# A change to a kernel

A Trainium2 kernel in raw Bass. Each change is traced through the code before it is run; then its result is given, and at the end why.

## The inputs

From the reference program:

~~~python
D_MODEL = 1024
BATCH = 1
SEQ = 512
DEPTH = 2
DEC_BATCH = 8
DEC_SEQ = 1
PAST_LEN = 2048
PAGE_SIZE = 128
N_A_LAYERS = DEPTH // 2
N_B_LAYERS = DEPTH - N_A_LAYERS
D_FF = 2816
HG_HEADS = 8
HG_DK = D_MODEL // HG_HEADS
HG_DV = D_MODEL // HG_HEADS
HG_CHUNK = 64
MLA_HEADS = 8
QK_NOPE = 128
QK_ROPE = 64
V_HEAD = 128
KV_RANK = 256
Q_RANK = 384
ROPE_THETA = 10000.0
Q_BLOCK = 128
EPS = 1e-6
SM_SCALE = (QK_NOPE + QK_ROPE) ** -0.5
kernel_name = 'hgrn2_mla_yoco_macaron_step'
_drawn_inputs = setup_inputs
def setup_inputs(seed: int = 0) -> dict:
    key = jax.random.key(seed)
    ks = iter(jax.random.split(key, 40))
    D = D_MODEL
    n_pages = PAST_LEN // PAGE_SIZE
    n_pool = (DEC_BATCH * n_pages * 5) // 4
    def nrm(shape, scale):
        return scale * jax.random.normal(next(ks), shape, jnp.float32)
    def gain(shape):
        return 1.0 + nrm(shape, 0.02)
    page_table = jax.random.permutation(next(ks), n_pool)[: DEC_BATCH * n_pages]
    page_table = page_table.reshape(DEC_BATCH, n_pages).astype(jnp.int32)
    return {
        'x_prompt': nrm((BATCH, SEQ, D), 1.0),
        'x_sample': nrm((DEC_BATCH, DEC_SEQ, D), 1.0),
        'c_prompt': nrm((BATCH, D), 1.0),
        'c_sample': nrm((DEC_BATCH, D), 1.0),
        'state_hgrn': nrm((N_A_LAYERS, DEC_BATCH, HG_HEADS, HG_DK, HG_DV), 0.5),
        'cache_ckv': nrm((n_pool, PAGE_SIZE, KV_RANK), 1.0),
        'cache_krope': nrm((n_pool, PAGE_SIZE, QK_ROPE), 1.0),
        'page_table': page_table,
        'w_ada': nrm((DEPTH, D, 9 * D), 0.5 * D ** -0.5),
        'b_ada': nrm((DEPTH, 9 * D), 0.02),
        'g_norm': gain((DEPTH, 3, D)),
        'w_ffn_gu': nrm((DEPTH, 2, D, 2 * D_FF), D ** -0.5),
        'w_ffn_down': nrm((DEPTH, 2, D_FF, D), D_FF ** -0.5),
        'hg_w_in': nrm((N_A_LAYERS, D, 4 * D), D ** -0.5),
        'hg_lb': nrm((N_A_LAYERS + 1, D), 0.5),
        'hg_g_out': gain((N_A_LAYERS, D)),
        'hg_w_out': nrm((N_A_LAYERS, D, D), D ** -0.5),
        'kv_w_ada': nrm((D, 2 * D), 0.5 * D ** -0.5),
        'kv_b_ada': nrm((2 * D,), 0.02),
        'kv_g_norm': gain((D,)),
        'kv_w_down': nrm((D, KV_RANK + QK_ROPE), D ** -0.5),
        'kv_g_latent': gain((KV_RANK,)),
        'kv_w_uk': nrm((KV_RANK, MLA_HEADS, QK_NOPE), KV_RANK ** -0.5),
        'kv_w_uv': nrm((KV_RANK, MLA_HEADS, V_HEAD), KV_RANK ** -0.5),
        'q_w_down': nrm((N_B_LAYERS, D, Q_RANK), D ** -0.5),
        'q_g_norm': gain((N_B_LAYERS, Q_RANK)),
        'q_w_up': nrm((N_B_LAYERS, Q_RANK, MLA_HEADS, QK_NOPE + QK_ROPE), Q_RANK ** -0.5),
        'attn_w_out': nrm((N_B_LAYERS, MLA_HEADS * V_HEAD, D), (MLA_HEADS * V_HEAD) ** -0.5),
        'g_final': gain((D,)),
    }
def setup_inputs(seed=0):
    import zlib
    import numpy as np
    out = dict(_drawn_inputs(seed))
    spreads = {}
    factors = {'cache_ckv': 5.157,
     'cache_krope': 8.0,
     'g_norm': 3.114,
     'hg_g_out': 8.0,
     'kv_g_norm': 8.438,
     'kv_g_latent': 8.012,
     'q_g_norm': 8.0,
     'g_final': 2.732,
     'kv_b_ada': 2.759}
    for name, (base, spread) in spreads.items():
        noise = np.random.default_rng([zlib.crc32(name.encode()), seed]).standard_normal(out[name].shape)
        drawn = base * np.exp(spread * noise) if base else spread * noise
        out[name] = __import__('jax').numpy.asarray(drawn.astype(out[name].dtype))
    for name, factor in factors.items():
        out[name] = (out[name] * factor).astype(out[name].dtype)
    return out
~~~

## The kernel

This version passes the check below. Parts that the changes do not touch are left out, as marked.

~~~python
from contextlib import ExitStack, contextmanager
import concourse.bass as bass
from concourse import mybir
F32 = mybir.dt.float32
F32R = mybir.dt.float32r
U32 = mybir.dt.uint32
I32 = mybir.dt.int32
ALU = mybir.AluOpType
ACT = mybir.ActivationFunctionType
AX_X = mybir.AxisListType.X
P = 128
D = 1024
KD = D // P
NP = 512
NS = 8
NT = NP + NS
# ... lines 17 to 41 left out
ADA_S = KD // ADA_K
ADA_W = 256
CG = 4
GW = P // CG
C_L0, C_KV, C_L1 = 0, 72, 88
NMOD = 160
# ... lines 48 to 50 left out
K_ID, K_ROT, K_CAUS, K_COMB, K_NEW, K_END = 0, 128, 256, 384, 400, 464
# ... lines 52 to 67 left out
class Tally:
    def __init__(self):
        self.n, self.per, self.i = {}, {}, None
    def add(self, key, by=1):
        self.n[key] = self.n.get(key, 0) + by
    def at(self, key, extra=0, times=1):
        v = self.n.get(key, 0) * times + extra
        if self.i is not None and self.per.get(key, 0):
            return self.i * (self.per[key] * times) + v
        return v
    def words(self, k):
        passes = range(self.count if self.i is not None else 1)
        assert len({STREAM[k + n * self.per.get("split", 0)] for n in passes}) == 1, k
        return STREAM[k]
    @contextmanager
    def loop(self, eng, count, per):
        before = dict(self.n)
        with eng.Fori(0, count) as i:
            self.i, self.per, self.count = i, per, count
            yield i
        self.i = None
        for k in list(self.n):
            step = self.n[k] - before.get(k, 0)
            assert step == per.get(k, 0), (k, step, per.get(k, 0))
            self.n[k] = before.get(k, 0) + count * step
        self.per = {}
def hgrn_events(slab, normed=True):
    t = lambda a, n: [("tiles", a, n)]
    g = lambda kind, j=0: [(kind, j, 0)]
    ada = lambda j: g("ada", slab + j)
    norm = lambda kind: g(kind) if normed else []
    comb = g("comb") if slab == ADA_S - 2 else []
# ... lines 100 to 106 stand in the diff
    g = lambda kind, j=0: [(kind, j, 0)]
# ... lines 108 to 114 stand in the diff
    return [("fresh", 0, 16), ("finish", 0, 0), ("ada", 0, 0), ("ada", 1, 0), ("finish", 1, 0), ("tiles", 16, 16),
            ("ada", 2, 0), ("ada", 3, 0), ("comb", 0, 0), ("finish", 3, 0)]
def build(nc, a, y_prompt, y_sample, st_prompt, st_sample, ckv_prompt, kr_prompt, ckv_sample, kr_sample):
    ctx = ExitStack()
    with ctx:
        at = [(nc.sbuf_base + 63) // 64 * 64]
        def place(name, shape, dt=F32, where=None):
            words = 1
# ... lines 123 to 128 left out
        def group(first, *parts):
            out, off = [], first
# ... lines 131 to 149 left out
        bias = place("bias", [P, NMOD])
# ... lines 151 to 153 left out
        scz = place("scz", [P, KD, GW])
        cst = place("cst", [P, K_COMB])
        ident = cst[:, K_ID:K_ID + P]
# ... lines 157 to 159 left out
        ones = place("ones", [P, P])
        eps = place("eps", [P, 1])
# ... lines 162 to 205 left out
        (og, gg, qs, fg, kk, vv), e3 = group(
            ar, ("og", [P, H, NT], F32), ("gg", [P, H, NT], F32), ("qs", [P, 2, NT], F32), ("fg", [P, 2, NT], F32),
            ("kk", [P, 2, NT], F32), ("vv", [P, 2, NT], F32))
        (sgs, s1), e19 = group(scr, ("sgs", [P, 2, NT], F32), ("s1", [P, NT], F32))
        sgx, s2 = sgs[:, 0, :], sgs[:, 1, :]
# ... lines 211 to 214 left out
        (ss,), e5 = group(lat, ("ss", [P, 2, NS, P], F32))
        (kvo, st), e6 = group(e5, ("kvo", [P, 4, P], F32), ("st", [P, 4, P], F32))
# ... lines 217 to 315 left out
        att_read = [sem(f"att_bank_read{j}") for j in range(2)]
        level_ready = sem("level_operands_ready")
# ... lines 318 to 401 left out
        def _(sp):
            T = Tally()
            def slot(loads):
# ... lines 405 to 408 left out
                for dst, src in loads(raw[r][:]):
                    sp.dma_start(dst, src).then_inc(landed[r], LAND // len(loads(raw[r][:])))
# ... lines 411 to 423 left out
            def ada(view, col, s):
# ... lines 425 to 511 left out
        def _(pool):
# ... lines 513 to 534 left out
            def head_out(h, q):
                pool.wait_ge(st_done, T.at("head", 1))
                pool.nop(nofuse=True)
                pool.dma_start(st_p_v[bass.ds(h, 1)].rearrange("a k v -> (a k) v"), st[:, 3, :]).then_inc(st_out, 16)
                pool.wait_ge(ss_done, T.at("head", 3, 2))
# ... lines 540 to 542 left out
                pool.wait_ge(st_out, T.at("head", 16, 16))
                pool.sem_inc(st_free, 1)
                pool.wait_ge(ss_out[q], T.at(f"head{q}", 16, 16))
                pool.wait_ge(outs_read, T.at("head", 1))
# ... lines 547 to 587 left out
        def _(pe):
            T = Tally()
            def split():
# ... lines 591 to 612 left out
            def ada(slab):
# ... lines 614 to 618 left out
                if slab == 0 and (T.n.get("ada", 0) or T.i is not None):
                    pe.wait_ge(rows_copied, T.at("ada"))
                w = raw[k0 % RAW][:].rearrange("p (k n) -> p k n", k=ADA_K)
                for kk in range(ADA_K):
                    k = ADA_K * slab + kk
                    for g in range(CG):
                        mm = pe.matmul(ps[g * GW:(g + 1) * GW, 6, 0:ADA_W], scz[:, k, :],
                                       w[:, kk, g * ADA_W:(g + 1) * ADA_W], start=(k == 0), stop=(k == KD - 1),
                                       tile_position=(0, g * GW))
# ... lines 628 to 631 left out
            def ada_comb():
                pe.wait_ge(rows_copied, T.at("ada"))
                if T.n.get("comb", 0) or T.i is not None:
                    pe.wait_ge(mods_added, T.at("comb"))
# ... lines 636 to 648 left out
            def x_squares():
                pe.wait_ge(xsq_added, T.at("xn", KD - 1, KD - 1))
                pe.wait_ge(xsq_done, T.at("xn", KD, KD))
                for t in (1, 0):
                    c = slice(t * HT, (t + 1) * HT)
                    pe.matmul(pair[2][:, t, :], ones[:], rstd[:, c], start=True, stop=False)
                    pe.matmul(pair[2][:, t, :], ones[:], sq[:, (KD - 1) % 2, c], start=False, stop=True).then_inc(x_stats, 1)
# ... lines 656 to 792 left out
            def hgrn_step(events, q, first):
                def att():
                    b = T.n.get("att", 0) % 2
                    pe.wait_ge(att_read[b], T.at(f"att{b}", 1))
                    T.add("att")
                    T.add(f"att{b}")
                    return ps[:, 4 + b, :], att_done[b]
                for kind, j, n in events:
                    if kind == "fresh":
                        split()
# ... lines 803 to 807 left out
                    elif kind == "tiles":
                        for idx in range(j, j + n):
                            c, k = divmod(idx, KD)
                            hi, lo = slabs(KD, 2 * P)
                            if k == 0:
                                if c == 0:
                                    split()
                                    if not first:
                                        pe.wait_ge(i_read, T.at("proj"))
                                elif c == 1:
                                    if not first:
                                        pe.wait_ge(g_read, T.at("proj"))
                                elif c == 2:
                                    split()
                                    pe.wait_ge(q_read, T.at("proj", 1))
                                else:
                                    pe.wait_ge(f_read, T.at("proj", 1))
# ... lines 825 to 827 left out
                            if k == 7:
# ... lines 829 to 831 left out
                                if c == 3:
                                    T.add("proj")
                    elif kind == "first_out":
                        for idx in range(j, j + n):
                            c, k = divmod(idx, 4)
                            if idx == 0:
                                pe.wait_ge(i_read, T.at("proj"))
                                pe.wait_ge(head_hi, 4)
                            if idx == 4:
                                pe.wait_ge(g_read, T.at("proj"))
# ... lines 842 to 844 left out
                    elif kind == "ada":
                        ada(j)
                    elif kind == "comb":
                        ada_comb()
                    elif kind == "stat":
                        pe.wait_ge(head_sq, T.at("ns", 1))
                        out, done = att()
                        pe.matmul(out, ones[:], s1[:, 0:NP], start=True, stop=True).then_inc(done, 1)
                        T.add("ns")
                    elif kind == "stats":
                        out, done = att()
                        pe.matmul(out[:, 0:NS], ones[:], s1[:, NP:NT], start=True, stop=True).then_inc(done, 1)
                    elif kind == "vt":
                        out, done = att()
                        pe.wait_ge(v_ready, T.at("head", 1))
                        pe.wait_ge(fk_done, T.at("head", 1))
                        pe.wait_ge(q_ready, T.at("head", 1))
                        for c in range(4):
                            mm = pe.transpose(out[:, c * P:(c + 1) * P], vv[:, q, c * P:(c + 1) * P], ident)
                        mm.then_inc(done, 1)
                    elif kind == "level":
                        if j:
                            pe.wait_ge(level_ready, T.at("level", j))
                        out, done = att()
                        for c in range(4):
                            s = slice(c * P, (c + 1) * P)
                            mm = pe.matmul(later(out[:, s], j), kk[:, q, s], later(qs[:, q, s], j), start=True, stop=True)
                        mm.then_inc(done, 1)
                    elif kind == "outer":
                        out, done = att()
                        for b in range(4):
                            v = vv[:, q, NP + 4 * j + b:NP + 4 * j + b + 1].broadcast_to([P, P])
                            mm = pe.matmul(out[:, b * P:(b + 1) * P], v, ident, start=True, stop=True)
                        mm.then_inc(done, 1)
                    elif kind == "kt":
                        pe.wait_ge(level_ready, T.at("level", 8))
                        T.add("level", 8)
                        out, done = att()
                        for c in range(4):
                            mm = pe.transpose(out[:, c * P:(c + 1) * P], kk[:, q, c * P:(c + 1) * P], ident)
# ... lines 885 to 892 stand in the diff
                    elif kind == "out":
                        out, done = att()
                        for c in range(4):
                            s = slice(c * P, (c + 1) * P)
                            if c == 1:
                                pe.wait_ge(st_done, T.at("head", 1))
                            mm = pe.matmul(out[:, s], vn[:, c, :], attn[:, s], start=True, stop=(c == 0))
                            if c:
                                mm = pe.matmul(out[:, s], st[:, c - 1, :], qs[:, q, s], start=False, stop=True)
                        mm.then_inc(done, 1)
# ... lines 903 to 913 stand in the diff
            pe.wait_ge(s_c, 16 * 3)
            for c in range(KD):
                mm = pe.transpose(ps[:, 4, c * SEQS:(c + 1) * SEQS], cr[:, c * P:(c + 1) * P], ident[0:SEQS, 0:SEQS])
            mm.then_inc(start_t, 1)
            pe.wait_ge(s_xin, 16 * 5)
            for c in range(KD):
                if c >= 4:
                    pe.wait_ge(x_placed, c - 3)
                for t in range(4):
                    mm = pe.transpose(ps[:, c % 4, t * P:(t + 1) * P], xr[:, t, c * P:(c + 1) * P], ident)
                mm.then_inc(x_t, 1)
            pe.wait_ge(start_c, 1)
            for c in range(KD):
                mm = pe.transpose(ps[:, 4, 128 + c * NS:128 + (c + 1) * NS], xs[:, c * P:(c + 1) * P], ident[0:NS, 0:NS])
            mm.then_inc(x_t, 1)
            for s in range(ADA_S):
                ada(s)
            pe.wait_ge(s_in, 16 * 10)
            pe.transpose(ps[:, 5, 0:NVEC], vrow[:], ident[0:NVEC, 0:NVEC])
            pe.transpose(ps[:, 5, 128:128 + C_L1], brow0[:], ident[0:C_L1, 0:C_L1])
            pe.transpose(ps[:, 5, 256:256 + NMOD - C_L1], brow1[:], ident[0:NMOD - C_L1, 0:NMOD - C_L1]
                         ).then_inc(start_t, 1)
            ada_comb()
            for s in range(ADA_S):
                ada(s)
            ada_comb()
            pe.wait_ge(x_placed, KD + 1)
# ... lines 941 to 947 stand in the diff
                    hgrn_step(hgrn_events(2 * q), q, False)
            hgrn_step(last_events(), 1, False)
            second_out()
            ffn(0, 1, hn_hi, hn_lo, hidden_a)
            hi, lo = slabs(KD, 256)
            split()
            pe.wait_ge(x_upd, T.at("res", 1))
# ... lines 955 to 959 left out
            split()
# ... lines 961 to 964 left out
            def latent_rows(t):
# ... lines 966 to 969 left out
                for r in range(RK):
                    pe.transpose(o[:, r * P:(r + 1) * P], z[:, r, s], ident)
                pe.transpose(o[:, KV:KV + ROPE], kr2[0:ROPE, s], ident[0:ROPE, 0:ROPE]).then_inc(nat_t, 1)
# ... lines 973 to 990 left out
            for s, n in ((0, 2), (1, 1)):
                hi, lo = slabs(KD, 256 if s == 0 else P)
                split()
# ... lines 994 to 1002 left out
            def queries(hp):
                hi, lo = slabs(QK, 384)
                split()
# ... lines 1006 to 1023 left out
            def keys(hp):
                hi, lo = slabs(RK, 256)
                split()
                b = T.n.get("att", 0) % 2
                pe.wait_ge(att_read[b], T.at(f"att{b}", 1))
# ... lines 1029 to 1048 left out
            def head_values(hp):
                hi, lo = slabs(RK, 256)
                split()
# ... lines 1052 to 1064 left out
            def sample_queries(hp):
                b = T.n["att"] % 2
                pe.wait_ge(att_read[b], T.at(f"att{b}", 1))
# ... lines 1068 to 1078 left out
            for hp in range(4):
# ... lines 1080 to 1089 left out
                for u in range(len(units) + 3):
                    if u == 2 and hp:
                        head_values(hp)
                    if u < 8:
# ... lines 1094 to 1096 left out
                        pe.wait_ge(att_read[b], T.at(f"att{b}", 1))
# ... lines 1098 to 1133 left out
            def turn(b, g):
# ... lines 1135 to 1149 left out
            def scores(b):
# ... lines 1151 to 1155 left out
                for step in range(4):
                    for g in range(CG):
# ... lines 1158 to 1163 left out
                        mm = pe.matmul(o, qpad[:, b % 2, step, :], k, start=(step == 0), stop=(step == 3),
                                       tile_position=(0, g * GW))
# ... lines 1166 to 1175 left out
            def values(b):
                pe.wait_ge(pts_copied, b + 1)
                for c in range(4):
                    for g in range(CG):
                        p = 4 * g + c
                        mm = pe.matmul(ps[g * GW:(g + 1) * GW, 7, 0:KV], pts[:, c, g * GW:(g + 1) * GW],
                                       pg[b % 3][:, p * KV:(p + 1) * KV], start=(c == 0), stop=(c == 3),
                                       tile_position=(0, g * GW))
# ... lines 1184 to 1199 left out
            pe.transpose(ps[0:NS, 3, 2 * P:2 * P + GW], snew[:], ident[0:GW, 0:GW]).then_inc(part_t, 1)
            pe.wait_ge(wts_made, 1)
            pe.transpose(ps[:, 2, 0:NS], den[:].rearrange("s g h -> s (g h)"), ident[0:NS, 0:NS]).then_inc(wts_t, 1)
# ... lines 1203 to 1249 left out
        def _(act):
            T = Tally()
            def split_hi():
# ... lines 1253 to 1256 left out
                if n:
# ... lines 1258 to 1262 left out
                    act.activation(w_hi[:, r, 0:n], raw[r][:, 0:n], ACT.Copy).then_inc(hi_done, 1)
                T.add("split")
            def ada(slab):
                split_hi()
                if slab == ADA_S - 1:
                    act.wait_ge(slot_used, T.at("slot", 1))
                    if T.n.get("ada", 0) or T.i is not None:
                        act.wait_ge(comb_done, T.at("ada"))
                    act.activation(rows[:], ps[:, 6, 0:ADA_W], ACT.Copy).then_inc(rows_copied, 1)
                    T.add("ada")
                T.add("slot")
            def squares(n, source, out):
                for c in range(n):
                    src = source(c)
                    if c >= 2:
                        act.wait_ge(stats_done, T.at("sq", c - 1))
                    act.activation(out[:, c % 2, :], src, ACT.Square).then_inc(sq_done, 1)
                T.add("sq", n)
            def take_root(n, out, dst):
                act.wait_ge(stats_done, T.at("sq"))
                act.activation(two(dst), pair[out], ACT.Sqrt, scale=1.0 / (n * P), bias=eps[:, 0:1]).then_inc(root_done, 1)
# ... lines 1284 to 1291 left out
            def x_root_of():
                act.wait_ge(x_stats, T.at("xn", 1, 2))
                act.activation(root8[:], ps[:, 5, NP - HT:HT], ACT.Sqrt, scale=1.0 / D, bias=eps[:, 0:1]).then_inc(x_root_s, 1)
                act.wait_ge(x_stats, T.at("xn", 2, 2))
                act.activation(two(root[:]), pair[2], ACT.Sqrt, scale=1.0 / D, bias=eps[:, 0:1]).then_inc(x_root, 1)
                T.add("xn")
            def scaled(c, xh):
                if c == 0:
                    act.wait_ge(amod_done, T.at("norm", 1))
                    T.add("norm")
                act.activation(xh[:, c, 0:NP], x[:, c, 0:NP], ACT.Copy, scale=amod[:, c, 0:1]).then_inc(aff_done, 1)
            def hidden(root=False):
# ... lines 1304 to 1308 left out
                act.activation(sg[:, b, :], sg[:, b, :], ACT.Silu, bias=bcol[:, b:b + 1]).then_inc(silu_done, 1)
                T.add("up")
                T.add("slot")
            def ffn(l, j, xh=None, stats=True, beside=None):
                for half, mn in ((0, MFA), (1, MFB)):
# ... lines 1314 to 1322 left out
                    for c in range(KD):
                        split_hi()
                        T.add("slot")
                        if half and c % 2:
                            for n in (c - 1, c):
# ... lines 1328 to 1330 left out
                                else:
                                    act.activation(yt[:, n, :], x[:, n, :], ACT.Copy, scale=vec[:, V_FINAL + n:V_FINAL + n + 1]
# ... lines 1333 to 1350 left out
            def hgrn_step(events, q, h):
                def att():
                    b = T.n.get("att", 0) % 2
                    T.add("att")
                    T.add(f"att{b}")
                    return ps[:, 4 + b, :], att_done[b], T.at(f"att{b}"), att_read[b]
                for kind, j, n in events:
                    if kind in ("tiles", "fresh"):
                        if j in (0, LATE) or n == 16:
                            split_hi()
                        for c in range(4):
                            if not j < 8 * (c + 1) <= j + n:
                                continue
                            if c == 0:
                                if kind == "fresh":
                                    x_root_of()
                                act.wait_ge(q_read, T.at("proj", 1))
                                act.activation(sgx, qs[:, 1 - q, :], ACT.Sigmoid, bias=bcol[:, 0:1]).then_inc(act_part, 1)
                            elif c == 1:
                                act.wait_ge(f_read, T.at("proj", 1))
                                act.activation(s2, s1[:], ACT.Sigmoid, scale=-1.0, bias=bcol[:, 2:3])
                                act.activation(s1[:], s1[:], ACT.Sigmoid, bias=bcol[:, 1:2]).then_inc(f_sig, 1)
                                T.add("slot")
                            elif c == 2:
                                act.wait_ge(i_read, T.at("proj", 1))
                                act.activation(vv[:, 1 - q, :], vv[:, 1 - q, :], ACT.Identity, bias=bcol[:, 3:4]
# ... lines 1377 to 1379 left out
                    elif kind == "finish" and j == 3:
                        act.wait_ge(g_read, T.at("proj", 1))
                        act.wait_ge(q_ready, T.at("proj", 1))
                        act.nop(nofuse=True)
                        hn = 0 if h is None else h + 1
                        act.activation(sgx.unsqueeze(1), gg[:, bass.ds(hn, 1), :], ACT.Sigmoid, bias=bcol[:, 4:5]
                                       ).then_inc(act_part, 1)
                        T.add("proj")
# ... lines 1388 to 1394 left out
                    elif kind == "ada":
                        ada(j)
                    elif kind == "square":
                        act.wait_ge(fk_done, T.at("proj", 0 if j else 1))
                        if j == 2:
                            act.wait_ge(head_hi, H - 1)
                            for b in range(2):
                                act.wait_ge(att_read[b], T.at(f"att{b}", 1))
                        act.nop(nofuse=True)
                        act.activation(s1[:].unsqueeze(1), og[:, bass.ds(h if j == 2 else h - 1, 1), :], ACT.Square
                                       ).then_inc(head_sq, 1)
                        T.add("ns")
                    elif kind == "stat":
                        src, done, count, read = att()
                        act.wait_ge(done, count)
                        act.activation(s2[:, 0:NP], src, ACT.Sqrt, scale=1.0 / P, bias=eps[:, 0:1]).then_inc(read, 1)
                        b0 = (T.n["att"] - 1) % 2
                        act.wait_ge(read, T.at(f"att{b0}", 1))
                        act.sem_inc(head_root, 1)
                    elif kind == "stats":
                        src, done, count, read = att()
                        act.wait_ge(done, count)
                        act.activation(s2[:, NP:NT], src[:, 0:NS], ACT.Sqrt, scale=1.0 / P, bias=eps[:, 0:1]).then_inc(read, 1)
                        b0 = (T.n["att"] - 1) % 2
                        act.wait_ge(read, T.at(f"att{b0}", 1))
                        act.sem_inc(head_root_s, 1)
                    elif kind == "vt":
                        src, done, count, read = att()
                        act.wait_ge(done, count)
                        act.activation(vn[:].rearrange("p c k -> p (c k)"), src, ACT.Copy).then_inc(read, 1)
                    elif kind == "kt":
                        src, done, count, read = att()
                        act.wait_ge(done, count)
                        act.activation(kn_n[:].rearrange("p c k -> p (c k)"), src, ACT.Copy).then_inc(read, 1)
                    elif kind == "outer":
                        src, done, count, read = att()
                        act.wait_ge(done, count)
                        act.wait_ge(ss_done, T.at("head", j + 1, 2))
                        for b in range(4):
                            t = NP + 4 * j + b
                            mm = act.activation(kvo[:, b, :], src[:, b * P:(b + 1) * P], ACT.Copy, scale=kk[:, q, t:t + 1])
                        mm.then_inc(read, 1)
                    elif kind == "out":
                        src, done, count, read = att()
                        act.wait_ge(done, count)
                        act.activation(og[:, bass.ds(h, 1), 0:NP], src.unsqueeze(1), ACT.Copy).then_inc(read, 1)
                    elif kind == "outs":
# ... lines 1442 to 1453 stand in the diff
                        att()
            act.dma_start(cst[:], a["consts"][:, 0:K_COMB]).then_inc(s_c, 16)
            act.dma_start(cr[0:1, :], a["c_prompt"]).then_inc(s_c, 16)
            act.dma_start(cr[1:SEQS, :], a["c_sample"]).then_inc(s_c, 16)
            act.sem_inc(gate_read, 1)
            for j in range(2):
                act.sem_inc(att_read[j], 1)
# ... lines 1461 to 1467 left out
            act.activation(vec[:], ps[:, 5, 0:NVEC], ACT.Copy).then_inc(start_c, 1)
            act.activation(bias[:, 0:C_L1], ps[:, 5, 128:128 + C_L1], ACT.Copy).then_inc(start_c, 1)
            act.activation(bias[:, C_L1:NMOD], ps[:, 5, 256:256 + NMOD - C_L1], ACT.Copy).then_inc(start_c, 1)
            act.wait_ge(low_ready, 1)
            act.activation(low[:, 1, :], low[:, 0, :], ACT.Sigmoid, scale=-1.0).then_inc(low_done, 1)
            act.wait_ge(low_done, 1)
            act.activation(low[:, 0, :], low[:, 0, :], ACT.Sigmoid).then_inc(low_done, 1)
            for s in range(ADA_S):
                ada(s)
            act.wait_ge(x_placed, KD + 1)
            for c in range(KD):
                scaled(c, hn_hi)
            for s in range(ADA_S):
                ada(s)
            for c in range(KD):
                x_square(c)
# ... lines 1484 to 1490 stand in the diff
            hgrn_step(last_events(), 1, 7)
            second_out(hn_hi)
            ffn(0, 1, hn_hi)
            def biased(n, dst):
                act.wait_ge(z_read, n + 1)
                act.activation(dst, dst, ACT.Identity, bias=bcol[:, n % 3:n % 3 + 1]).then_inc(z_ready, 1)
            split_hi()
# ... lines 1498 to 1509 left out
            def latents(m):
                if m == 0:
                    take_root(RK, 2, tn[:, 1, :])
                for t in {2: (0, 1), 3: (2, 3, 4)}.get(m, ()):
# ... lines 1514 to 1516 left out
                    act.activation(dst, ps[0:n, 4 + t % 2, 0:KV + ROPE], ACT.Copy).then_inc(nat_read, 1)
# ... lines 1518 to 1526 left out
            def att():
                b = T.n.get("att", 0) % 2
                T.add("att")
                T.add(f"att{b}")
                return ps[:, 4 + b, :], att_done[b], T.at(f"att{b}"), att_read[b]
            def queries(hp):
# ... lines 1533 to 1536 left out
                act.activation(two(qrz[:]), pair[0], ACT.Copy).then_inc(qr_copied, 1)
# ... lines 1538 to 1540 left out
                act.activation(two(qn[:, 0, :]), pair[1], ACT.Copy).then_inc(q_copied[0], 1)
                act.wait_ge(slot_used, T.at("slot", 1))
                act.activation(two(qn[:, 1, :]), pair[1], ACT.Copy).then_inc(q_copied[1], 1)
                T.add("slot")
            def head_values(hp):
                act.wait_ge(slot_used, T.at("slot", 1))
                act.activation(vh[:].rearrange("p (a c) n -> p a (c n)", a=2), ps[:, 2:4, :], ACT.Copy).then_inc(vh_copied, 1)
                T.add("slot")
            for hp in range(4):
# ... lines 1550 to 1554 left out
                src, done, count, read = att()
                act.wait_ge(done, count)
                act.activation(ukt[:].rearrange("p s r k -> p (s r k)"), src, ACT.Copy).then_inc(ukt_copied, 1)
                act.wait_ge(slot_used, T.at("slot", 1))
                act.activation(kn[:], ps[:, 0:2, :], ACT.Copy).then_inc(kn_copied, 1)
                act.wait_ge(ukt_copied, hp + 1)
                act.sem_inc(read, 1)
                T.add("slot")
                if hp == 0:
                    head_values(hp)
                    for c in range(QK):
                        act.wait_ge(qz_normed, c + 1)
                        act.activation(qc_hi[:, c, :], qz[:, c, :], ACT.Copy).then_inc(qc_rounded, 1)
# ... lines 1568 to 1570 left out
                for u in range(10):
# ... lines 1572 to 1575 left out
                    if u < 8:
# ... lines 1577 to 1580 left out
                        src, done, count, read = att()
                        act.wait_ge(nb_done, w + 1)
                        act.activation(pp[:, w % 3, 0:n], src[:, 0:n], ACT.Exp, bias=nb[:, w:w + 1], scale=SM_SCALE,
                                       accum_out=rsum[:, w:w + 1]).then_inc(read, 1)
                    if u >= 2:
# ... lines 1586 to 1588 left out
                        act.activation(ppt[:, w % 2, 0:n], ps[:, 6 + w % 2, 0:n], ACT.Copy).then_inc(pt_copied, 1)
            def copy_pages(b, g):
                bank = 4 * (g % 2)
                act.wait_ge(ct_t, 4 * b + g + 1)
                if g % 2 == 0:
                    act.activation(cts[:, g, :, :], ps[:, bank:bank + 2, :], ACT.Copy).then_inc(ct_copied_a, 1)
                else:
                    act.activation(ctr[:, g, :], ps[:, bank + 2, 0:256], ACT.Copy).then_inc(ct_copied_a, 1)
            def weights(b):
                act.wait_ge(smax_done, b + 1)
                act.activation(srow[:], ps[:, 3, :], ACT.Exp, bias=snb[:, b:b + 1], scale=SM_SCALE,
                               accum_out=ssum[:, b:b + 1]).then_inc(exp_done, 1)
            def weights_t(b):
                act.wait_ge(pts_t, b + 1)
                act.activation(pts[:].rearrange("p c n -> p (c n)"), ps[:, 7, :], ACT.Copy).then_inc(pts_copied, 1)
# ... lines 1604 to 1615 left out
            act.activation(em[:], dm[:], ACT.Exp, scale=SM_SCALE).then_inc(rescaled, 1)
# ... lines 1617 to 1619 left out
            def copy_y(w):
# ... lines 1621 to 1624 left out
                act.activation(ynat[:, t, c] if t < 4 else yns[:, c], ps[0:n, 4 + w % 4, :], ACT.Copy,
                               scale=rtok[0:n, t, 0:1]).then_inc(y_copied[0], 1)
            act.wait_ge(y_sums, 1)
            act.activation(rtok[:, 0:4, :], ps[:, 0, 0:8].rearrange("p (t a) -> p t a", a=2), ACT.Sqrt, scale=1.0 / D,
                           bias=eps[:, 0:1])
# ... lines 1630 to 1635 left out
        def _(dve):
# ... lines 1637 to 1656 left out
            def add_mods(col):
                dve.wait_ge(comb_done, T.at("comb", 1))
# ... lines 1659 to 1674 left out
            def add_square(c):
# ... lines 1676 to 1680 left out
                first = sq[:, 0, :] if c == 1 else rstd[:]
                dve.tensor_tensor(rstd[:], first, sq[:, c % 2, :], ALU.add).then_inc(xsq_added, 2 if c == 1 else 1)
            def make_gate(base, factor):
                dve.wait_ge(mods_added, T.at("comb"))
# ... lines 1685 to 1688 left out
            def factors(base, gain):
                dve.wait_ge(mods_added, T.at("comb"))
# ... lines 1691 to 1694 left out
                dve.wait_ge(amod_done, T.at("norm"))
            def shifts(base, xh, xl):
                dve.wait_ge(mods_added, T.at("comb"))
# ... lines 1698 to 1713 left out
            def norm(xh, xl):
                T.add("xn")
                dve.wait_ge(x_root_s, T.at("xn"))
                link(dve.reciprocal(rs8[:], root8[:]))
                samples(xh, xl)
                dve.wait_ge(x_root, T.at("xn"))
                dve.reciprocal(rstd[:, 0:NP], root[:, 0:NP])
                link(dve.memset(rstd[:, NP:NT], 1.0))
# ... lines 1722 to 1841 left out
            def hgrn_step(events, q, h, hnext, ada_col=None):
                def att():
                    b = T.n.get("att", 0) % 2
                    T.add("att")
                    T.add(f"att{b}")
                    return ps[:, 4 + b, :], att_done[b], T.at(f"att{b}"), att_read[b]
                for kind, j, n in events:
                    if kind in ("tiles", "fresh"):
# ... lines 1850 to 1853 left out
                        for c in range(4):
                            if not j < 8 * (c + 1) <= j + n:
                                continue
                            if c == 0:
                                if kind == "fresh":
                                    norm(hn_hi, hn_lo)
                                dve.wait_ge(proj_mid, T.at("proj", 1, 2))
                                column(0, 0)
                                dve.tensor_tensor(two(qs[:, 1 - q, :]), pair[0], two(rstd[:]), ALU.mult).then_inc(q_read, 1)
                            elif c == 1:
# ... lines 1864 to 1866 left out
                                dve.tensor_tensor(two(s1[:]), pair[1], two(rstd[:]), ALU.mult).then_inc(f_read, 1)
                                T.add("slot")
                            elif c == 2:
                                dve.wait_ge(proj_mid, T.at("proj", 2, 2))
                                column(3, 0)
                                dve.tensor_tensor(two(vv[:, 1 - q, :]), pair[0], two(rstd[:]), ALU.mult).then_inc(i_read, 1)
                            else:
                                dve.wait_ge(slot_used, T.at("slot", 1))
                                column(4, 1)
                                dve.tensor_tensor(gg[:, bass.ds(hnext, 1), :].rearrange("p a (h n) -> p (a h) n", h=2),
                                                  pair[1], two(rstd[:]), ALU.mult).then_inc(g_read, 1)
                                T.add("slot")
                    elif kind == "finish":
                        if j == 0:
                            dve.wait_ge(act_part, T.at("proj", 1, 2))
                            dve.scalar_tensor_tensor(qs[:, 1 - q, :], qs[:, 1 - q, :], bcol[:, 0:1], sgx, ALU.add, ALU.mult
                                                     ).then_inc(q_ready, 1)
                        elif j == 1:
                            dve.wait_ge(f_sig, T.at("proj", 1))
                            lb, ub = low[:, 0, bass.ds(hnext, 1)], low[:, 1, bass.ds(hnext, 1)]
                            dve.tensor_scalar(fg[:, 1 - q, :], s1[:], ub, lb, ALU.mult, ALU.add)
                            dve.tensor_scalar(kk[:, 1 - q, :], s2, ub, None, ALU.mult).then_inc(fk_done, 1)
                        else:
                            dve.wait_ge(act_part, T.at("proj", 2, 2))
                            g = gg[:, bass.ds(hnext, 1), :]
                            dve.scalar_tensor_tensor(g, g, bcol[:, 4:5], sgx.unsqueeze(1), ALU.add, ALU.mult
                                                     ).then_inc(g_ready, 1)
                            T.add("proj")
# ... lines 1895 to 1904 left out
                    elif kind == "ada":
                        ada_slot()
                    elif kind in ("stat", "stats"):
                        att()
                    elif kind == "invert":
                        dve.wait_ge(head_root, T.at("ns", 1))
                        dve.reciprocal(s2[:, 0:NP], s2[:, 0:NP])
                    elif kind == "apply":
                        n = h if j == 2 else h - 1
                        dve.wait_ge(head_root_s, T.at("ns", 1))
                        link(dve.reciprocal(s2[:, NP:NT], s2[:, NP:NT]))
                        head = bass.ds(n, 1)
                        link(dve.tensor_tensor(s1[:].unsqueeze(1), og[:, head, :], s2.unsqueeze(1), ALU.mult))
                        link(dve.scalar_tensor_tensor(s1[:].unsqueeze(1), s1[:].unsqueeze(1), vec[:, bass.ds(n + V_HG, 1)],
                                                      gg[:, head, :], ALU.mult, ALU.mult))
                        dve.nop(nofuse=True)
                        split_act(s1[:].unsqueeze(1), o_hi[:, head, :], o_lo[:, head, :], head_hi)
                        T.add("ns")
                    elif kind == "comb":
                        add_mods(ada_col)
                    elif kind == "level":
                        src, done, count, read = att()
                        dve.wait_ge(done, count)
                        qh, kh, fh = qs[:, q, 0:NP], kk[:, q, 0:NP], fg[:, q, 0:NP]
                        if j == 0:
                            dve.tensor_tensor(qh, qh, fh, ALU.mult).then_inc(level_ready, 1)
                            dve.tensor_tensor(attn[:].rearrange("p (c t) -> p c t", c=4),
                                              src.rearrange("p (c t) -> p c t", c=4),
                                              ident.unsqueeze(1).broadcast_to([P, 4, P]), ALU.mult).then_inc(read, 1)
# ... lines 1934 to 1949 left out
                        dve.copy_predicated(later(attn[:], j).rearrange("p (c b) m -> p c b m", c=4),
                                            picked.unsqueeze(1).broadcast_to([P, 4, P // (2 * m), m]),
                                            later(src, j).rearrange("p (c b) m -> p c b m", c=4)).then_inc(read, 1)
                    elif kind == "state":
                        src, done, count, read = att()
                        dve.wait_ge(done, count)
                        dve.wait_ge(st_free, T.at("head", 1))
                        link(dve.tensor_copy(st[:, 0, :], src[:, 0:P]))
                        for c in range(1, 4):
                            ins = dve.scalar_tensor_tensor(st[:, c, :], st[:, c - 1, :], tot[:, NP - 8 + c:NP - 7 + c],
                                                           src[:, c * P:(c + 1) * P], ALU.mult, ALU.add)
# ... lines 1961 to 1963 left out
                        dve.wait_ge(st_done, T.at("head", 1))
                        dve.sem_inc(read, 1)
                    elif kind == "outer":
                        src, done, count, read = att()
                        b0 = (T.n["att"] - 1) % 2
                        dve.wait_ge(read, T.at(f"att{b0}", 1))
                        if j == 0:
                            dve.wait_ge(ss_in[q], T.at(f"head{q}", 16, 16))
                        for b in range(4):
                            t = 4 * j + b
# ... lines 1974 to 1980 stand in the diff
                        T.add(f"head{q}")
            def small_norm(chunks, n, gain, hi, lo):
                dve.wait_ge(root_done, T.at("root", 1))
                T.add("root")
                link(dve.reciprocal(tn[:, 1, :], tn[:, 1, :]))
                for c in range(n):
                    link(dve.scalar_tensor_tensor(chunks[:, c, :], chunks[:, c, :], vec[:, gain + c:gain + c + 1],
# ... lines 1988 to 1993 left out
            dve.memset(ones[:], 1.0)
            dve.memset(eps[:], EPS)
# ... lines 1996 to 1998 left out
            dve.tensor_copy(ident_r[:], ident)
            dve.tensor_reduce(sel[:], ident.rearrange("p (g h) -> p h g", g=CG)[:, 0:H, :], AX_X, ALU.add)
# ... lines 2001 to 2020 left out
                add_square(c)
            ffn(0, 0, C_L0 + 16, hidden_a, (hn_hi, hn_lo), (C_L0 + 24, V_NORM + 8, hn_hi, hn_lo), C_L0 + 8 * ADA_FIRST)
            dve.wait_ge(s_pt, 16 * SUB)
            dve.wait_ge(lane_done, 1)
            link(dve.tensor_scalar(lane[:], lane[:], SUB - 1, None, ALU.bitwise_and))
            link(dve.tensor_scalar(pt_sb[:], pt_sb[:], float(SUB), None, ALU.mult))
            dve.tensor_tensor(idx[:], pt_sb[:], lane[:].broadcast_to([P, NS]), ALU.add).then_inc(idx_ready, 1)
# ... lines 2028 to 2034 stand in the diff
                    hgrn_step(hgrn_events(2 * q), q, i * 2 + (2 - q), i * 2 + (3 - q), i * 8 + (C_L0 + 64))
            hgrn_step(last_events(), 1, 7, None, C_L1)
            second_out(C_L0 + 48, V_NORM + 16, hn_hi, hn_lo)
            ffn(0, 1, C_L0 + 64, hidden_a, (hn_hi, hn_lo), (C_KV, V_KVN, hn_hi, hn_lo), C_L1 + 8)
            def latent(n, dst, m):
                if m == 0 and n in (0, 3):
                    dve.wait_ge(z_done, 1 + 2 * (n // 3))
# ... lines 2042 to 2049 left out
            norm(hn_hi, hn_lo)
# ... lines 2051 to 2082 left out
            norm(hnb_hi, hnb_lo)
# ... lines 2084 to 2102 left out
            def att():
                b = T.n.get("att", 0) % 2
                T.add("att")
                T.add(f"att{b}")
                return ps[:, 4 + b, :], att_done[b], T.at(f"att{b}"), att_read[b]
            link(dve.tensor_copy(dup[:].rearrange("p (a n) -> p a n", a=2),
                                 ident[0:ROPE, 0:ROPE].unsqueeze(1).broadcast_to([ROPE, 2, ROPE])))
# ... lines 2110 to 2124 left out
            for hp in range(4):
# ... lines 2126 to 2130 left out
                src, done, count, read = att()
                dve.wait_ge(done, count)
                for s in range(2):
                    for r in range(RK):
                        dve.tensor_copy(ql[:, r, :, 2 * hp + s], src[:, (2 * s + r) * NS:(2 * s + r + 1) * NS])
                dve.tensor_copy(qrs[:, :, 2 * hp], qr[0:ROPE, 0, NP:NT])
                dve.tensor_copy(qrs[:, :, 2 * hp + 1], src[0:ROPE, 4 * NS:5 * NS]).then_inc(read, 1)
                for u in range(9):
# ... lines 2139 to 2141 left out
                    if u < 8:
                        w = 8 * hp + u
                        t = u % 4
                        src, done, count, read = att()
                        dve.wait_ge(done, count)
# ... lines 2147 to 2214 left out
            dve.tensor_tensor(dm[:, 0:CG, :], by_group(0), fan(tm[:]), ALU.subtract).then_inc(diff_done, 1)
# ... lines 2216 to 2220 left out
            dve.tensor_tensor(den[:], em[:, 0:CG, :], fan(rden[:]), ALU.mult).then_inc(wts_made, 1)
# ... lines 2222 to 2226 left out
            dve.tensor_tensor(selw[:], sel[:].unsqueeze(1).broadcast_to([P, NS, H]),
                              wts[:].unsqueeze(2).broadcast_to([P, NS, H]), ALU.mult).then_inc(selw_done, 1)
# ... lines 2229 to 2253 left out
_OUTS = [(1, NP, D), (NS, 1, D), (1, 1, H, P, P), (1, NS, H, P, P), (1, NP, KV), (1, NP, ROPE), (NS, 1, KV),
# ... lines 2255 to 2279 left out
def kernel(**inputs):
# ... lines 2281 to 2291 left out
    outs = [nc.dram_tensor(f"out_{i}", s, _mybir.dt.float32, kind="ExternalOutput").ap() for i, s in enumerate(_OUTS)]
# ... lines 2293 to 2295 left out
~~~

## The check

Each version is built for the chip and then run in the instruction-level simulator with its race detector on. The run must end, and the outputs must be finite and agree with the reference within bounds. A version can fail by a data race, a semaphore race, a deadlock, NaN or inf, wrong values, a read of memory that it has not written, or a refusal by the build. The simulator fills memory that was never written with NaN and refuses most reads of bytes that still belong to an earlier tile.

## Change 1, to the kernel above

~~~diff
--- before.py
+++ after.py
@@ -100,7 +100,7 @@
     return (g("vt") + t(0, 3) + g("level", 0) + t(3, 3) + g("level", 1) + t(6, 3) + g("level", 2) + g("finish", 0)
             + t(9, 3) + g("level", 3) + t(12, 2) + g("outer", 0) + t(14, 2) + ada(0) + g("level", 4) + g("finish", 1)
             + norm("square") + t(16, 2) + g("level", 5) + t(18, 2) + g("outer", 1) + t(20, 2) + g("level", 6) + t(22, 2)
-            + norm("stat") + g("level", 7) + t(24, 2) + g("outs", normed) + g("kt") + t(26, 2) + g("state")
+            + norm("stat") + g("level", 7) + t(24, 2) + g("outs", normed) + g("kt") + t(26, 2) + g("turn") + g("state")
             + t(28, 2) + norm("invert") + g("out") + t(30, 2) + ada(1) + comb + g("finish", 3) + norm("apply") + g("end"))
 def last_events():
     t = lambda a, n: [("first_out", a, n)]
@@ -108,7 +108,7 @@
     return (g("vt") + t(0, 2) + g("level", 0) + t(2, 2) + g("level", 1) + t(4, 2) + g("level", 2) + t(6, 2)
             + g("level", 3) + t(8, 2) + g("outer", 0) + t(10, 2) + g("level", 4) + g("square", 1) + t(12, 2) + g("level", 5)
             + t(14, 2) + g("ada", 2) + g("outer", 1) + t(16, 2) + g("level", 6) + t(18, 2) + g("stat") + g("level", 7)
-            + g("outs", True) + t(20, 2) + g("kt") + t(22, 2) + g("state") + g("invert") + g("out") + g("apply")
+            + g("outs", True) + t(20, 2) + g("kt") + t(22, 2) + g("turn") + g("state") + g("invert") + g("out") + g("apply")
             + t(24, 2) + g("end") + g("square", 2) + t(26, 2) + g("stat") + g("stats") + g("invert") + g("apply", 2) + t(28, 4)
             + g("ada", 3) + g("comb"))
 def project_events():
@@ -885,8 +885,6 @@
                         mm.then_inc(done, 1)
                     elif kind == "state":
                         out, done = att()
-                        other = T.n["att"] % 2
-                        pe.wait_ge(att_read[other], T.at(f"att{other}", 1))
                         for c in range(4):
                             mm = pe.matmul(out[:, c * P:(c + 1) * P], kn_n[:, c, :], vn[:, c, :], start=True, stop=True)
                         mm.then_inc(done, 1)
@@ -903,11 +901,17 @@
                     elif kind == "outs":
                         out, done = att()
                         pe.wait_ge(ss_done, T.at("head", 3, 2))
-                        for b in range(NS):
-                            mm = pe.matmul(out[:, b:b + 1], ss[:, q, b, :], qs[:, q, NP + b:NP + b + 1],
-                                           start=True, stop=True)
+                        for g in range(CG):
+                            mm = pe.matmul(out[g * GW:(g + 1) * GW, 0:2 * P], qs[:, q, NT - GW:NT],
+                                           ss[:, q, 2 * g:2 * g + 2, :].rearrange("p b v -> p (b v)"), start=True, stop=True,
+                                           tile_position=(0, g * GW))
                         if j:
-                            mm = pe.matmul(out[:, NS:2 * NS], ones[:], s1[:, NP:NT], start=True, stop=True)
+                            mm = pe.matmul(out[:, 2 * P:2 * P + NS], ones[:], s1[:, NP:NT], start=True, stop=True)
+                        mm.then_inc(done, 1)
+                    elif kind == "turn":
+                        out, done = att()
+                        for e in range(2):
+                            mm = pe.transpose(out[:, e * P:(e + 1) * P], kvo[:, e, :], ident)
                         mm.then_inc(done, 1)
                     elif kind == "end":
                         T.add("head")
@@ -941,7 +945,7 @@
             ffn(0, 0, hn_hi, hn_lo, hidden_a)
             hgrn_step(project_events(), 1, True)
             hgrn_step(hgrn_events(0, False), 0, False)
-            per = {"slot": 8, "lo": 4, "ada": 1, "comb": 1, "proj": 2, "att": 32, "att0": 16, "att1": 16, "level": 16,
+            per = {"slot": 8, "lo": 4, "ada": 1, "comb": 1, "proj": 2, "att": 34, "att0": 17, "att1": 17, "level": 16,
                    "head": 2, "ns": 2}
             with T.loop(pe, 3, per):
                 for q in (1, 0):
@@ -1442,12 +1446,21 @@
                         src, done, count, read = att()
                         act.wait_ge(done, count)
                         if j:
-                            act.activation(s2[:, NP:NT], src[:, NS:2 * NS], ACT.Sqrt, scale=1.0 / P, bias=eps[:, 0:1]
+                            act.activation(s2[:, NP:NT], src[:, 2 * P:2 * P + NS], ACT.Sqrt, scale=1.0 / P, bias=eps[:, 0:1]
                                            ).then_inc(head_root_s, 1)
-                        act.activation(og[:, bass.ds(h, 1), NP:NT], src[:, 0:NS].unsqueeze(1), ACT.Copy).then_inc(read, 1)
+                        act.activation(kvo[:, 0:2, :].rearrange("p b v -> p (b v)"), src[:, 0:2 * P], ACT.Copy
+                                       ).then_inc(read, 1)
                         b0 = (T.n["att"] - 1) % 2
                         act.wait_ge(read, T.at(f"att{b0}", 1))
                         act.sem_inc(outs_read, 1)
+                    elif kind == "turn":
+                        src, done, count, read = att()
+                        act.wait_ge(done, count)
+                        for e in range(2):
+                            first = (GW - NS) + e * (P + 1)
+                            mm = act.activation(og[:, bass.ds(h, 1), NP + e:NT:2],
+                                                src[:, first:first + 3 * (GW + 2) + 1:GW + 2].unsqueeze(1), ACT.Copy)
+                        mm.then_inc(read, 1)
                     elif kind == "end":
                         T.add("head")
                     elif kind in ("level", "state"):
@@ -1484,7 +1497,7 @@
             ffn(0, 0, hn_hi)
             hgrn_step(project_events(), 1, None)
             hgrn_step(hgrn_events(0, False), 0, 0)
-            per = {"slot": 8, "split": 8, "ada": 1, "proj": 2, "att": 32, "att0": 16, "att1": 16, "head": 2, "ns": 2}
+            per = {"slot": 8, "split": 8, "ada": 1, "proj": 2, "att": 34, "att0": 17, "att1": 17, "head": 2, "ns": 2}
             with T.loop(act, 3, per) as i:
                 for q in (1, 0):
                     hgrn_step(hgrn_events(2 * q), q, i * 2 + (2 - q))
@@ -1974,7 +1987,7 @@
                             ins = dve.scalar_tensor_tensor(ss[:, q, t, :], ss[:, q, t, :], fg[:, q, NP + t:NP + t + 1],
                                                            kvo[:, b, :], ALU.mult, ALU.add)
                         ins.then_inc(ss_done, 1)
-                    elif kind in ("vt", "kt", "out", "outs"):
+                    elif kind in ("vt", "kt", "out", "outs", "turn"):
                         att()
                     elif kind == "end":
                         T.add("head")
@@ -2028,7 +2041,7 @@
             dve.wait_ge(s_tab, 16)
             hgrn_step(project_events(), 1, None, 0, C_L0 + 56)
             hgrn_step(hgrn_events(0, False), 0, 0, 1)
-            per = {"slot": 8, "split": 8, "hi": 4, "comb": 1, "proj": 2, "att": 32, "att0": 16, "att1": 16, "head": 2,
+            per = {"slot": 8, "split": 8, "hi": 4, "comb": 1, "proj": 2, "att": 34, "att0": 17, "att1": 17, "head": 2,
                    "head0": 1, "head1": 1, "ns": 2, "chain": 30}
             with T.loop(dve, 3, per) as i:
                 for q in (1, 0):
~~~

### Trace

1. Hunks in order.
- Event lists: `turn` goes between `kt` and `state`, with one tile event between `kt` and `turn`, in both `hgrn_events` and `last_events`.
- PE `state`: the wait on `att_read[other]` goes.
- PE `outs`: eight one-column matmuls become four column-tiled matmuls. The stationary operand is `qs[:, q, NT - GW:NT]` and the output is `out[32g:32g+32, 0:256]`. The norm sum moves to columns 256:264. PE `turn` is new: two transposes of `kvo`.
- `per` on PE: att 34, att0/att1 17.
- ACT `outs`: copies into `kvo[:, 0:2, :]`. ACT `turn`: writes og samples through stride 34.
- `per` on ACT; DVE `turn` only counts; `per` on DVE.

2. Counts. A normed step has vt 1, level 8, outer 2, stat 1, outs, kt, turn, state, out 5, which is 17. Two steps give 34. The first, un-normed step has 16, so the loop starts with an even count and each pass is even: 17 on each bank. All three engines count `turn`. This matches 34/17/17.

3. Is `kn_n` ready for `state` without the removed wait? The order is kt on bank b, turn on 1-b, state on b. `att()` in `state` executes `pe.wait_ge(att_read[b], T.at(f"att{b}", 1))`, which now covers kt's read. That read is incremented by the `kn_n` copy itself. vn came from vt, much earlier on the same bank sequence. The removed line is replaced by the bank wait.

4. Is `kvo` written before `turn` reads it? outs uses the same bank as turn, two allocations earlier. The wait in `turn` therefore requires outs's `read`, which the `kvo` copy increments. The ACT queue is FIFO, and the norm root precedes that copy and reads the same bank. Closed.

5. May ACT overwrite `kvo` at outs while DVE still reads it for outer 1? PE's outs holds on `pe.wait_ge(ss_done, T.at("head", 3, 2))`, and `ss_done` follows the last kvo read of outer 1. ACT then waits for PE's `done`. The next step's outer writes kvo on ACT, which has by then waited for turn's `done`. Ordered both ways.

6. Indices. The stationary columns are 488..519, so sample token b is row 24+b of each 32-row group. Group g holds states 2g and 2g+1 in column blocks e=0,1. The useful row is p = 32g+24+2g+e. After transpose it is column 128e + p.
- e=0: 24, 58, 92, 126. The code gives first=24, step 34, end 127: four elements.
- e=1: 153, 187, 221, 255. The code gives first=24+129=153, end 256: four elements.
- The targets are 512+e, step 2: tokens 2g+e. The values land correctly; the other rows are discarded.

7. Legality. Output starts 0/32/64/96 match `tile_position=(0, g * GW)`. 256 fp32 columns plus 8 fit a 2 KiB bank. Each matmul is start and stop, nothing accumulates, so the bit clearing described in the Trainium skill's PSUM page does no damage. The four column tiles write disjoint quadrants, and that page quotes that different column tiles may access one bank at once. All banks belong to the att pair, with SBUF `kvo` as transpose input.

8. Who writes the stationary operand? Formerly outs read `qs[:, q, NP + b:...]`, sample columns only, which the level passes do not touch. Now it also reads prompt columns 488..511. On DVE, `qh = qs[:, q, 0:NP]` is updated: at j=0 by `dve.tensor_tensor(qh, qh, fh, ALU.mult).then_inc(level_ready, 1)`. Is qs also written after level 7? Lines 1934 to 1949, the bodies of later levels, are left out. The printed uses decide what is needed: PE level j reads `later(qs[:, q, s], j)`, so a scale for the next level must follow that read. The `out` event multiplies `qs[:, q, s]` with `st[:, c - 1, :]`, the state at the start of a 128-token chunk, so qs must carry decay from the chunk's start. At level 7 (halves of 64) the later half carries decay only from its own half, so its multiplication by the first half's total has to come after PE's level 7 matmul. For chunk 3 that later half is 448..511, which contains 488..511. `kt` waiting on `T.at("level", 8)` agrees: operands still change after level 7, and the eighth increment announces it.

9. Does any wait put PE's outs behind that DVE write? In `last_events` the order is stat, level 7, outs, with no tile between.
- Level 7 waits for `level_ready` 7 of this head.
- Outs calls `att()`, whose bank is that of stat, two allocations back; stat's `read` is raised by ACT's root, not by DVE's level 7.
- `ss_done` at 2·head+3 is reached at outer 1, before DVE's level 6.
- The wait for eight comes only in `kt`, after outs.

So after PE's level 7 signals `done`, DVE may scale qs 448..511 while PE loads qs 488..519 as the stationary operand. Nothing orders them.

10. Is it closed inside `hgrn_events`? There `t(24,2)` intervenes. At idx 24, c=3 waits `f_read` at `T.at("proj", 1)`, raised by DVE at tiles 14..15, before level 7. Lines 825 to 827 are left out, so a wait there is unknown. The un-normed step has level 6's bank two back, again too early. `last_events`, using `first_out`, has no intervening event at all, so its case stands regardless.

11. Would harmless values excuse it? Rows 0..23 of each group are dropped, so the output numbers stay right and finite. The access is still a read of bytes another engine writes, and the detector judges the access.

12. Remaining place: PE `turn` and ACT `turn` ordering of og. The og write precedes `out`'s og write on the same FIFO queue, and last_events' `square` 2 waits both att_read banks. No second fault found.

13. Weighing: arithmetic, counts, bank rotation and kvo lifetimes hold. The widened qs read in outs against DVE's level 7 scaling is unordered, with qs's last scaling inferred from the printed use in `out`. No deadlock or earlier refusal is visible, so a data race on qs is expected first.

Verdict before the run: it fails with a data race (chance of passing: 8 in 100).

### Result

The version failed with a data race.

~~~text
RaceCondition: Single-core race (core 0)
WRITE(qs_113) without proper synchronization with prior op READ(qs_113) which is PE instruction #3903, but this WRITE is only synchronized with PE instructions through #3887.
Prior Instruction I-5272 :  PE Matmult out=[dt.float32@ps_set+395776:[[4096, 32], [1, 256]]] in=[dt.float32@ss_125_set+768:[[2048, 128], [1, 256]], dt.float32@qs_113_set+488:[[1040, 128], [1, 32]]] start_tensor_calc=True stop_tensor_calc=True tile_size=(128, 32) tile_position=(0, 96)  update:S[att_bank_multiplied1]++1
Current Instruction I-18268 : DVE TensorTensor out=[dt.float32@qs_113_set+64:[[1040, 128], [128, 4], [1, 64]]] in=[dt.float32@qs_113_set+64:[[1040, 128], [128, 4], [1, 64]], dt.float32@tot_122_set+496:[[512, 128], [2, 4], [0, 64]]] op=AluOpType.mult  update:S[level_operands_ready]++1
~~~

## Trying a fix

Steps 8 to 10 found it. The write scales 448..511; the read is `outs` matmul g=3, columns 488..519. Its increment without a norm sum places it in the un-normed step, left open by step 10. `outs` must wait for the eighth `level_ready`, in every event list.

~~~diff
--- before.py
+++ after.py
@@ -902,4 +902,5 @@
                         out, done = att()
                         pe.wait_ge(ss_done, T.at("head", 3, 2))
+                        pe.wait_ge(level_ready, T.at("level", 8))
                         for g in range(CG):
                             mm = pe.matmul(out[g * GW:(g + 1) * GW, 0:2 * P], qs[:, q, NT - GW:NT],
~~~

The eighth increment sits on the reported DVE write, so all four stationary reads now follow it. `level` is advanced only in `kt`, the next event, whose identical wait shows the count is right. DVE's level 7 precedes its `outs` and should need nothing from PE's `outs`, so a deadlock is unlikely. No tally changes. The remaining risk is a fault in the `turn` path or a later reuse of `kvo` that the race hid. Chance of passing: 86 in 100.

The patched version passed the check.

The pass confirms that ordering `outs` behind the eighth `level_ready` ends the reported race; the patched version was not run on a chip. This is a cure. It gives up the overlap of DVE's level 7 with PE's `outs`; `kt` waits for the same count anyway. The try called `kt` the next event, which is true only in `hgrn_events`. In `last_events` the two `first_out` tiles of `t(20, 2)` stand between `outs` and `kt`, and they now come behind the wait as well. A padded copy of the sample queries would avoid it. That the reported write carries the eighth increment is likely, since the level bodies are left out. No run tested `turn` alone.

## Why change 1 failed

The rule is the checker's: bytes that one engine reads and another writes need an order, whether or not the results are used. Before the change `outs` read columns 512..519 alone, which the level passes, limited to `qs[:, q, 0:NP]`, do not touch, so it needed no wait for the last level.

On a chip the outputs should survive: rows 0..23 of each group come from the prompt columns and are discarded, and the sample columns are not written. Not run.

The trace in hindsight. Steps 8 and 9 decided it, and both hold.

Step 8 inferred a scaling after level 7 from the printed uses of `qs`, because the lines that do it are left out. The message shows such a write, by `tot`, which the trace could not name.

Step 10 left open a wait in lines 825 to 827. The reported pair lies in `hgrn_events(0, False)`, so whatever stands there did not order it. Step 9's firm case, `last_events`, has q=1 and is not the pair reported; the patched version's wait stands in the shared `outs` code and covers it too.

Recounted and holding: 17 allocations per normed step, 16 in the first, stride-34 picks 24..126 and 153..255. The trace named no second fault, and the patched version's pass showed none.

To carry over. When an operand is widened to fill a 32-column tile, list the writers of the added columns and find the wait that orders each one with the read, even if the extra result rows are thrown away.
